# A change to a kernel

A Trainium2 kernel in raw Bass. Each change is traced through the code before it is run; then its result is given, and at the end why.

## The inputs

From the reference program:

~~~python
D_MODEL = 2048
BATCH = 1
SEQ = 256
DEPTH = 1
CHUNK = 64
N_META = 16
Q_BLOCK = 128
N_BRANCH = 2
BRANCH_WIDTH = D_MODEL // 2
HD_A = 128
H_A = BRANCH_WIDTH // HD_A
KV_A = H_A // 2
ROT_A = HD_A // 4
H_IDX = D_MODEL // 128
D_IDX = 64
ROT_IDX = D_IDX // 4
TOPK_MAX = 256
DK_B = 128
H_B = BRANCH_WIDTH // DK_B
DV_B = BRANCH_WIDTH // H_B
ROPE_THETA = 500000.0
EPS = 1e-6
SPLIT_SIZES = (H_A * HD_A, KV_A * HD_A, KV_A * HD_A, BRANCH_WIDTH,
               H_IDX * D_IDX, D_IDX, H_IDX,
               H_B * DK_B, H_B * DK_B, H_B * DV_B, BRANCH_WIDTH,
               N_BRANCH * D_MODEL)
N_IN = sum(SPLIT_SIZES)
GRID_W = 64
HEAD_DIM = 128
N_Q_HEADS = 8
N_KV_HEADS = 2
Q_PER_KV = N_Q_HEADS // N_KV_HEADS
ATTN_W = N_Q_HEADS * HEAD_DIM
KV_W = N_KV_HEADS * HEAD_DIM
ROPE_THETA_2 = 10000.0
HYENA_W = D_MODEL - ATTN_W
HYENA_GROUPS = 8
HYENA_ORDER = 2
SHORT_TAPS = 3
FILTER_EMB = 33
FILTER_HIDDEN = 64
DECAY_TARGET = 1e-2
FAST_DECAY_PCT = 0.3
def setup_inputs(seed=0):
    out = dict(first_inputs(seed))
    for name, value in second_inputs(seed + 1).items():
        if name != "x":
            out[name + "_2"] = value
    return out
def setup_inputs(seed=0):
    import zlib
    import numpy as np
    out = dict(_drawn_inputs(seed))
    spreads = {}
    factors = {'hgrn_lb_logits': 8.0,
     'norm_g': 3.246,
     'q_norm_g': 8.0,
     'k_norm_g': 8.0,
     'idx_k_norm_g': 5.973,
     'hgrn_out_norm_g': 17.35,
     'b_gate_2': 64.0,
     'hy_conv_b_2': 52.792,
     'flt_b1_2': 64.0,
     'flt_b2_2': 64.0,
     'flt_b3_2': 64.0,
     'flt_freq_2': 64.0,
     'q_norm_g_2': 37.091,
     'k_norm_g_2': 28.661,
     'mix_norm_g_2': 2.901,
     'flt_w1_2': 8.0,
     'flt_w2_2': 8.0,
     'flt_w3_2': 8.0,
     'flt_w4_2': 8.0,
     'ffn_norm_g_2': 8.0}
    for name, (base, spread) in spreads.items():
        noise = np.random.default_rng([zlib.crc32(name.encode()), seed]).standard_normal(out[name].shape)
        drawn = base * np.exp(spread * noise) if base else spread * noise
        out[name] = __import__('jax').numpy.asarray(drawn.astype(out[name].dtype))
    for name, factor in factors.items():
        out[name] = (out[name] * factor).astype(out[name].dtype)
    return out
~~~

## The kernel

This version passes the check below. Parts that the changes do not touch are left out, as marked.

~~~python
import math
from contextlib import ExitStack
import numpy as np
import concourse.bass as bass
from concourse import mybir
F32 = mybir.dt.float32
F32R = mybir.dt.float32r
I32 = mybir.dt.int32
ALU = mybir.AluOpType
ACT = mybir.ActivationFunctionType
AX_X = mybir.AxisListType.X
P = 128
D = 2048
T = 256
NT = T // P
META = 16
TM = META + T
KEYS = ((0, 72), (72, 72), (144, 128))
KT = D // P
W = 512
EPS = 1e-6
BW = D // 2
BKT = BW // P
HA, KVA, HD = 8, 4, 128
HI, DI = 16, 64
TOPK = 64
CHUNK = 64
# ... lines 28 to 33 stand in the diff
C_WI, C_QB, C_FB, C_IB, C_ZB, C_GATES = 4160, 4176, 5200, 6224, 7248, 8272
HQ2, HKV2 = 8, 2
U_W = 3 * BW
PROJ2_W = U_W + BW + 2 * HKV2 * HD
FEATS, HID = 33, 64
D_FF = 5632
FKT = D_FF // P
GRID_W = 64
NEG, TAKEN, BIG = -2.0e38, -3.0e38, 1.0e30
ROUND = 12582912.0
PI_1 = 3.140625
PI_2 = float((np.array([math.pi - PI_1], np.float32).view(np.uint32) & np.uint32(0xFFFFF000)).view(np.float32)[0])
PI_3 = float(np.float32(math.pi - PI_1 - PI_2))
def hybrid_layers(nc, a, out):
    ctx = ExitStack()
    with ctx:
        base = 4224
        spot = [base]
        def at(name, shape, dt, offset):
            return nc.alloc_sbuf_tensor_at(name, shape, dt, offset=offset)
        def place(name, shape, dt=F32):
            t = at(name, shape, dt, spot[0])
            spot[0] += -(-4 * int(np.prod(shape[1:])) // 32) * 32
            return t
        raw = place("raw", [P, 4, 4, W])
# ... lines 59 to 66 stand in the diff
        vec_a = place("vec_a", [P, 96])
        vec_b = place("vec_b", [P, 74])
        vec_c = place("vec_c", [P, 37])
        g_q = place("g_q", [P, HD])
        g_k = place("g_k", [P, HD])
        g_i = place("g_i", [P, DI])
        g_o = place("g_o", [P, HD])
        g_q2 = place("g_q2", [P, HD])
        g_k2 = place("g_k2", [P, HD])
        rope_a = place("rope_a", [P, NT, 2, ROT_A // 2])
        rope_am = place("rope_am", [META, 2, ROT_A // 2])
        rope_i = place("rope_i", [P, NT + 1, 2, ROT_I // 2])
        rope_2 = place("rope_2", [P, NT, 2, 2, 32])
        masks_at = spot[0]
        masks = place("masks", [P, LEVELS + 1, P], I32)
        ones = place("ones", [P, 1])
        ms = place("ms", [P, 16])
        rt = place("rt", [P, 16])
        rs = place("rs", [P, 16])
        nw = place("nw", [P, 16])
        rx = place("rx", [P, 4])
        sm = place("sm", [P, 3, 4])
        lb = place("lb", [P, 3, HB])
        feat_sum = place("feat_sum", [P, P])
        w1_hi = place("w1_hi", [P, FEATS + 1], F32R)
        w1_lo = place("w1_lo", [P, FEATS])
        inv_norm = place("inv_norm", [P, BKT])
        top8 = place("top8", [P, 8])
        stage_g = place("stage_g", [P, P])
        vec_g = place("vec_g", [P, 32])
        rsb = place("rsb", [P, TM])
        rope_at = spot[0]
        rope_q = place("rope_q", [P, NT, 4, ROT_A // 2])
        rope_k = place("rope_k", [P, NT, 4, ROT_A // 2])
        rope_km = place("rope_km", [META, 4, ROT_A // 2])
        rsq = place("rsq", [P, 2, NT, 4])
        gcol = place("gcol", [P, 1])
# ... lines 104 to 118 stand in the diff
        y_at = spot_at(y0, FAR)
        y_hi = at("y_hi", [P, 2, BKT, T], F32R, y_at)
        y_lo = at("y_lo", [P, 2, BKT, T], F32R, y_at + 16 * KB)
        kw_raw = at("kw_raw", [P, KT, DI + HI], F32, y0)
        kw_hi = at("kw_hi", [P, KT, DI + HI], F32R, y0 + 5 * KB)
        kw_lo = at("kw_lo", [P, KT, DI + HI], F32R, y0 + 10 * KB)
        mg = at("mg", [P, KT, META], F32, y0 + 20 * KB)
        kwt = at("kwt", [DI + HI, TM], F32, y0 + 15 * KB)
        sqj = at("sqj", [P, P], F32, y0 + 31 * KB + 512)
        xt = at("xt", [P, NT, D], F32, d0)
        xm = at("xm", [META, D], F32, d0 + 16 * KB)
        junk = at("junk", [P, D], F32, d0 + 32 * KB)
        stage_a = at("stage_a", [96, P], F32, d0 + 40 * KB)
        stage_b = at("stage_b", [74, P], F32, d0 + 41 * KB)
        stage_c = at("stage_c", [37, P], F32, d0 + 42 * KB)
        z = at("z", [P, NT, D], F32, d0)
        sq = at("sq", [P, W], F32, x1_at + 13 * KB)
        v = at("v", [P, len(KEYS), KVA * HD], F32, d0 + 16 * KB)
        fbt = at("fbt", [P, HB, TM], F32, d0 + 21 * KB + 512)
        ib = at("ib", [P, NT, BW], F32, d0 + 30 * KB)
        ibm = at("ibm", [META, BW], F32, d0 + 38 * KB)
        FM_SLOTS = 3
        ibt = at("ibt", [P, FM_SLOTS, TM], F32, d0 + 42 * KB)
# ... lines 142 to 154 stand in the diff
        qt = at("qt", [P, HA, T], F32, a0)
        kt = at("kt", [P, KVA, TM], F32, a0 + 8 * KB)
        qit = at("qit", [P, HI // 2, T], F32, a0 + 14 * KB)
        kit = at("kit", [P, TM], F32, a0 + 22 * KB)
        wi = at("wi", [P, NT, HI], F32, a0 + 24 * KB + 512)
        s0 = a0 + 24 * KB + 640
        score = at("score", [P, NT, TM], F32, s0)
        relu = at("relu", [P, 2, 2 * TM], F32, s0 + 2176)
        logit = at("logit", [P, 2, TM], F32, s0 + 2176)
        silu_a = at("silu_a", [P, BW], F32, a0 + 18 * KB)
        prob = at("prob", [P, 2, TM], F32, s0 + 2 * 2176)
        pt = at("pt", [P, 2, 3, P], F32, a0 + 14 * KB)
        g0 = a0
        forget = at("forget", [P, 4, TM], F32, g0)
        back = at("back", [P, 4, TM], F32, g0 + 4352)
        hkey = at("hkey", [P, 4, TM], F32, g0 + 2 * 4352)
        hq = at("hq", [P, 4, T], F32, g0 + 3 * 4352)
        ql = at("ql", [P, 4, T], F32, g0 + 3 * 4352 + 4096)
# ... lines 173 to 179 left out
        sg = at("sg", [P, 2, NT, W], F32, d0 + 38 * KB)
        sg_early = at("sg_early", [P, 2, 2, NT, W], F32, x1_at)
        mt = at("mt", [P, NT, W], F32, d0 + 46 * KB)
        junk2 = at("junk2", [P, D], F32, h_at)
        x1t = at("x1t", [P, 4, 2, 4, T], F32R, d0)
        filt = at("filt", [P, 2, 4, W], F32, d0 + 60 * KB)
        f_arg = at("f_arg", [P, P], F32, d0)
        f_n = at("f_n", [P, P], F32, d0 + 512)
        f_m = at("f_m", [P, P], F32, d0 + 1024)
        f_r = at("f_r", [P, P], F32, d0 + 1536)
        f_h = at("f_h", [P, P], F32, d0 + 2048)
        f_w2 = at("f_w2", [P, P], F32, d0 + 2560)
        f_w3 = at("f_w3", [P, P], F32, d0 + 3072)
        f_w4 = at("f_w4", [P, 2 * BW], F32, d0 + 4 * KB)
        decay = at("decay", [P, NT, BW], F32, d0 + 12 * KB)
        taps = at("taps", [P, 2, NT, BW], F32, d0 + 20 * KB)
        absd = at("absd", [P, 2, NT, BW], F32, d0 + 36 * KB)
        t_cos = at("t_cos", [P, 2, P], F32, d0 + 76 * KB)
# ... lines 198 to 204 stand in the diff
        uq = at("uq", [P, 2, NT, W], F32, h_at + 8 * KB)
        zt = at("zt", [P, NT, BW], F32, h_at + 8 * KB)
        sq2 = at("sq2", [P, W], F32, h_at + 16 * KB)
        u = at("u", [P, 2, 2, T], F32, d0 + 32 * KB)
        dgm = at("dgm", [P, T], F32, d0 + 46 * KB)
        onesm = at("onesm", [P, P], F32, d0 + 47 * KB)
        ukv = at("ukv", [P, NT, W], F32, d0 + 40 * KB)
        kt2 = at("kt2", [P, HKV2, T], F32, d0 + 44 * KB)
        p2 = at("p2", [P, 2, 2, T], F32, d0 + 46 * KB)
        pt2 = at("pt2", [P, 2, 2, NT, P], F32, d0 + 50 * KB)
        spec = at("spec", [P, 4, W], F32, d0 + 48 * KB)
# ... lines 216 to 222 stand in the diff
        mt2 = at("mt2", [P, 4, T], F32, h_at + 16 * KB)
        hid = at("hid", [P, FKT, T], F32, d0)
        hid_junk = at("hid_junk", [P, D], F32, d0)
        st_at = spot_at(d0 + 76 * KB, FAR)
        st_hi = at("st_hi", [P, 2, 4, T], F32R, d0 + 44 * KB + FAR - PHASE)
        st_lo = at("st_lo", [P, 2, 4, T], F32R, st_at)
        gact = at("gact", [P, 4, T], F32, d0 + 60 * KB)
        hact = at("hact", [P, 4, T], F32, d0 + 64 * KB)
        dg2 = at("dg2", [P, T], F32, d0 + 68 * KB)
        onesq2 = at("onesq2", [P, P], F32, d0 + 70 * KB)
        zf = at("zf", [P, 3, 3, P], F32, x1_at)
        prod = at("prod", [P, 3, P], F32, x1_at + 4608)
        rest = at("rest", [P, 3, P], F32, x1_at + 6144)
        part = at("part", [P, 3, P], F32, x1_at + 7680)
        names = ["total", "shift", "lost", "lost2"]
        gp = {n: at(n, [P, P], F32, x1_at + 9216 + 512 * i) for i, n in enumerate(names)}
        ps = [ctx.enter_context(nc.psum_tensor(f"ps{i}", [P, W], F32)) for i in range(8)]
        def sem(name):
# ... lines 241 to 397 left out
        CHUNK_OF = {c[0]: n for n, c in enumerate(CHUNKS)}
# ... lines 399 to 402 left out
        CHUNKS2 = [U_W, U_W + W, U_W + BW] + [W * i for i in U_ORDER]
# ... lines 404 to 412 left out
        FM = [n for n, c in enumerate(CHUNKS) if c[2]]
# ... lines 414 to 434 left out
        H_BANK = [2 + k % 6 for k in range(KT)]
        IDX_AT = QI_AT[1] + 7
        IDX_UNITS = [(0, list(range(e + 6 * u, min(e + 6 * u + 6, HI), 2))) for u in range(3) for e in range(2)] \
            + [(1, [h]) for h in range(HI)]
# ... lines 439 to 459 left out
        assert HG_AT[0] >= ZB_AT + 4 and TOP_AT[1] + 8 < ATT_AT + 2 * HA and HG_END[1] + 10 <= 8 * Q_P1
# ... lines 461 to 494 left out
        def turned_operand(e):
            def part(w):
                hi, lo = [x1t[:, w // 2, i, 2 * (w % 2):2 * (w % 2) + 2, :] if e in (1, 2)
                          else (hf_hi, hf_lo, mg_hi, mg_lo)[i + 2 * (e == 0)][:, 2 * w:2 * w + 2, :] for i in range(2)]
                rows = [lo[:, x, :] for x in range(2)]
                if w == 0 and e:
                    rows = [x1t_first[x][:, :] if e in (1, 2) else hf_first[:, x, :] for x in range(2)]
                return hi, lo, rows
            return part
        def x1_low(k):
            return x1t_first[k][:, :] if k < 2 else x1t[:, k // 4, 1, k % 4, :]
# ... lines 506 to 515 left out
        def _(sp):
# ... lines 517 to 543 left out
            sp.dma_start(kw_raw[:, :, :], tile_rows(w_in, 0, D, slice(C_KI, C_KI + DI + HI))).then_inc(kw_in, 16)
            def load_halves(q, w, c0):
                for s in range(4):
                    sp.wait_ge(split_lo, 8 * q + 2 * s - 6)
                    sp.dma_start(raw[:, s, :, :].rearrange("p k (e n) -> p (k e) n", e=2),
                                 tile_rows(w, (s % 2) * BW, BW, slice(c0 + (s // 2) * T, c0 + (s // 2) * T + T))
                                 ).then_inc(raw_in[s], 16)
            for q, (c0, width, m) in enumerate(CHUNKS):
# ... lines 552 to 566 left out
            def load_branches2(j):
                for s in range(4):
# ... lines 569 to 571 left out
                    sp.dma_start(raw[:, s, :, :].rearrange("p k (e n) -> p (k e) n", e=2),
                                 tile_rows(w, 0, BW, slice(c0, c0 + T))).then_inc(raw_in[s], 16)
# ... lines 574 to 588 left out
            with sp.Fori(0, D_FF // W) as j:
                for i, w in enumerate((a["w_ffn_gate_2"][0], a["w_ffn_up_2"][0])):
                    for s in range(4):
                        sp.wait_ge(split_lo, 8 * (Q_FFN + i + 2 * j) + 2 * s - 6)
                        sp.dma_start(raw[:, s, :, :].rearrange("p k (e n) -> p (k e) n", e=2),
                                     tile_rows(w, (s // 2) * BW, BW, bass.ds(j * W + (s % 2) * T, T))
# ... lines 595 to 598 left out
            for s in range(4):
                q = Q_DOWN + FKT // 4 - 1
                sp.wait_ge(split_lo, 8 * q + 2 * s - 6)
                sp.dma_start(raw[:, s, :, :].rearrange("p (k e) n -> p k (e n)", e=2),
                             tile_rows(a["w_ffn_down_2"][0], D_FF - 4 * P + (s % 2) * 2 * P, 2 * P,
                                       slice((s // 2) * BW, (s // 2) * BW + BW))).then_inc(raw_in[s], 16)
# ... lines 605 to 611 left out
        def _(pool):
# ... lines 613 to 627 left out
            for half in range(2):
                lo, hi = HID * half, HID * half + HID
                stage_loads.append((stage_c[0:FEATS, lo:hi], a["flt_w1_2"][0]))
                for i, n in enumerate(("flt_b1_2", "flt_b2_2", "flt_b3_2", "flt_freq_2")):
                    stage_loads.append((stage_c[FEATS + i:FEATS + i + 1, lo:hi], a[n]))
            stage_loads.append((stage_g[0:32, :], a["b_gate_2"].rearrange("o (k p) -> (o k) p", p=P)))
            const_loads = [
# ... lines 635 to 640 left out
                (g_i[:, :], a["idx_k_norm_g"].broadcast_to([P, DI])),
# ... lines 642 to 649 left out
            assert len(later_loads) == N_LATER
            assert len(const_loads) == N_CONSTS and len(stage_loads) == N_STAGES
# ... lines 652 to 673 left out
            for g in range(FEATS // 3):
# ... lines 675 to 678 left out
                for n, (o, x, y, op) in enumerate((
# ... lines 680 to 689 left out
                for k in range(3):
                    for n, (o, x, y, op) in enumerate((
# ... lines 692 to 713 left out
        def _(act):
# ... lines 715 to 736 left out
            def keep_h_hi(k):
                act.wait_ge(h_turned, k + 1)
                act.activation(h_hi[:, k, META:TM], ps[H_BANK[k]][:, 0:T], ACT.Copy, scale=vec_a[:, k:k + 1]
# ... lines 740 to 747 left out
            def keep_turned_hi(g):
                for e in range(4):
                    for w, (at_slot, bank) in enumerate(TURNS[e]):
# ... lines 751 to 780 left out
            def keep_chunk(n):
# ... lines 782 to 788 left out
                elif c0 < C_KI:
                    dst = [qi[:, b, c0 - C_QI:c0 - C_QI + W] for b in range(NT)]
                elif c0 < C_FB:
                    dst = [qb[:, b, c0 - C_QB:c0 - C_QB + W] for b in range(NT)]
                elif c0 < C_GATES:
                    dst = [z[:, b, BW + c0 - C_ZB:BW + c0 - C_ZB + W] for b in range(NT)]
# ... lines 795 to 804 left out
                for b, d in enumerate(dst):
                    ins = act.activation(d, ps[3 * (n % 2) + b][:, 0:width], func, scale=rx[:, b:b + 1])
                ins.then_inc(chunk_kept, 1)
            def keep_units(g):
                for n in FM_BACK:
                    c0 = CHUNKS[n][0]
                    for u in range(4):
                        if g == 8 * n + 3 + 4 * (u // 2) + FM_COPY + 2 * (u % 2):
# ... lines 813 to 820 left out
                            to, to_m = {C_KA: (ka, kam), C_IB: (ib, ibm)}[first]
# ... lines 822 to 826 left out
            def squares(heads):
                act.wait_ge(rs_ready, n_roots[0])
                for i, (p, src, col) in enumerate(heads):
# ... lines 830 to 836 left out
            def square_step(g):
# ... lines 838 to 842 left out
                for b in range(NT):
                    if g == KA_AT - 1 + b:
                        act.wait_ge(fm_back, 4)
                        squares([(P, ka[:, b, x * HD:(x + 1) * HD], 4 * b + x) for x in range(KVA)]
                                + [(META, kam[:, x * HD:(x + 1) * HD], 8 + x) for x in range(KVA) if b])
# ... lines 848 to 850 left out
            def attention_step(g):
                for b in range(3):
                    if g == KA_AT + 1 + b:
                        act.wait_ge(rs_ready, n_roots[0])
                        for h in range(KVA):
                            cols = slice(h * HD, (h + 1) * HD)
                            x = kam[:, cols] if b == 2 else ka[:, b, cols]
# ... lines 858 to 860 left out
                for p, e in enumerate(QT_AT):
# ... lines 862 to 864 left out
                for h, e in enumerate(KT_AT):
# ... lines 866 to 896 left out
                for b in range(NT):
                    if g == ZA_AT + 2 * b:
# ... lines 899 to 902 left out
                        act.activation(silu_a[:, :], z[:, b, 0:BW], ACT.Sigmoid).then_inc(za_sig, 1)
                    if g == ZB_AT + 2 * b:
# ... lines 905 to 908 left out
                        act.activation(silu_a[:, :], z[:, b, BW:D], ACT.Sigmoid).then_inc(zb_sig, 1)
            def hgrn_step(g, half):
# ... lines 911 to 932 left out
                for c in range(NT):
                    if e == 7 + 2 * c:
                        act.wait_ge(hb_kept, 2 * half + c + 1)
                        squares([(P, qb[:, c, (4 * half + i) * HD:(4 * half + i + 1) * HD], 4 * c + i) for i in range(4)])
# ... lines 937 to 941 left out
            def branch_step(g):
                if 2 <= g < KT // 2:
                    for k in (2 * g, 2 * g + 1):
                        keep_h_hi(k)
                if g == META_AT + 2:
                    act.wait_ge(meta_stage, 2)
                    act.activation(h_hi[:, :, 0:META], mg[:, :, :], ACT.Copy).then_inc(meta_stage, 1)
# ... lines 949 to 951 left out
                if g == KW_AT + 3:
                    act.wait_ge(kw_stage, 3)
                    act.activation(kwt[:, :], ps[2][0:DI + HI, 0:TM], ACT.Copy).then_inc(kw_stage, 1)
# ... lines 955 to 967 left out
                if g == KWT_AT + 2:
                    act.wait_ge(kw_stage, 5)
                    for i in range(3):
                        p = META if i == 2 else P
                        ins = act.activation(kiw[0:p, i, :], ps[5][0:p, i * (DI + HI):(i + 1) * (DI + HI)],
# ... lines 973 to 982 left out
            def keep_y_hi(g):
                for i, (at_slot, bank) in enumerate(YT):
# ... lines 985 to 988 left out
            for n, (c0, width, m) in enumerate(CHUNKS):
# ... lines 990 to 1041 left out
            def attention2_step(g):
                for i in range(2):
                    for b in range(NT):
                        if g == QN2_AT[i] - 1 + b:
                            squares([(P, uq[:, i, b, x * HD:(x + 1) * HD], 4 * b + x) for x in range(4)])
                    if g == QN2_AT[i]:
                        root(P, 8)
                    if g == QT2_AT[i] + 2:
                        act.wait_ge(qk_turned, i + 1)
                        for p in range(2):
                            x = 4 * i + 2 * p
                            ins = keep_bank(qt2[:, x:x + 2, :].rearrange("p h t -> p (h t)"), 6 + p)
                        ins.then_inc(qk_kept, 1)
                if g == KN2_AT - 1:
                    squares([(P, ukv[:, b, x * HD:(x + 1) * HD], 2 * b + x) for b in range(NT) for x in range(HKV2)])
                if g == KN2_AT:
                    root(P, 4)
                if g == KT2_AT + 2:
                    act.wait_ge(qk_turned, 3)
                    keep_bank(kt2[:, :, :].rearrange("p h t -> p (h t)"), 6).then_inc(qk_kept, 1)
                i, r = divmod(g - ATT2_AT - 7, 3)
# ... lines 1063 to 1069 stand in the diff
                if r == 0 and 0 <= i < 8:
                    act.wait_ge(prob_turned, base_i + i + 1)
                    if i >= 2:
                        act.wait_ge(o_prod, base_i + i - 1)
                    keep_bank(pt2[:, i % 2, :, :, :].rearrange("p h k n -> p (h k n)"),
                              ATT2_BANK[i % 3]).then_inc(pt_kept, 1)
                i, r = divmod(g - ATT2_AT - 2, 3)
                if r == 0 and 0 <= i < 8:
                    act.wait_ge(logit_max, base_i + i + 1)
                    if i >= 2:
                        act.wait_ge(prob_turned, base_i + i - 1)
                    b, h = i // 4, 2 * (i % 4)
                    for x in range(2):
                        c = 2 * (i % 2) + x
                        ins = act.activation(p2[:, i % 2, x, :], ps[ATT2_BANK[i % 3]][:, x * T:(x + 1) * T], ACT.Exp,
                                             bias=sm[:, 0, c:c + 1], scale=rsq[:, h // 4, b, h % 4 + x:h % 4 + x + 1],
                                             accum_out=sm[:, 1, c:c + 1])
                    ins.then_inc(prob_ready, 1)
            def hyena_step(g):
                for v, e in enumerate(U_AT):
# ... lines 1090 to 1107 left out
                if 0 <= w < 4:
                    act.wait_ge(z_turned, 4)
                    for i in (2 * w, 2 * w + 1):
                        act.activation(ut[:, 2 * BKT + i, :], ut[:, 2 * BKT + i, :], ACT.Copy,
                                       scale=vec_a[:, 64 + i:65 + i]).then_inc(z_biased, 1)
                for i in range(4):
                    if g == ZS_AT[i] + 2:
# ... lines 1115 to 1117 left out
                        act.activation(even[:, :], ps[ZS_BANK[i][0]][:, :], ACT.Copy).then_inc(z_even, 1)
# ... lines 1119 to 1187 left out
        def _(dve):
# ... lines 1189 to 1210 left out
            def keep_turned_lo(g):
                for e in range(4):
                    for w, (at_slot, bank) in enumerate(TURNS[e]):
                        if g == at_slot + 2:
                            hi, lo, rows = turned_operand(e)(w)
                            dve.wait_ge(turn_hi, 8 * e + w + 1)
                            if e == 2 and w == 0:
                                for x in range(2):
                                    ins = dve.tensor_tensor(rows[x], merged2[:, x, :], hi[:, x, :].bitcast(F32), ALU.subtract)
                            elif e == 2:
                                ins = dve.tensor_tensor(lo, merged2[:, 2 * w:2 * w + 2, :], hi.bitcast(F32), ALU.subtract)
                            elif e % 2 == 0:
                                ins = dve.tensor_tensor(lo, ps[bank][:, :].rearrange("p (k t) -> p k t", t=T),
                                                        hi.bitcast(F32), ALU.subtract)
                            else:
                                for x in range(2):
                                    c = 16 * (1 + e // 2) + 2 * w + x
                                    ins = dve.scalar_tensor_tensor(rows[x], ps[bank][:, x * T:(x + 1) * T],
                                                                   vec_a[:, c:c + 1], hi[:, x, :].bitcast(F32),
# ... lines 1230 to 1241 left out
            dve.tensor_copy(vec_a[:, 0:KT], ps[1][:, 0:KT]).then_inc(vec_kept, 1)
            dve.wait_ge(vec_kept, 1)
            def keep_h_lo(k):
                dve.wait_ge(h_hi_kept, k + 1)
                dve.scalar_tensor_tensor(h_lo[:, k, META:TM], ps[H_BANK[k]][:, 0:T], vec_a[:, k:k + 1],
                                         h_hi[:, k, META:TM].bitcast(F32), ALU.mult, ALU.subtract).then_inc(h_lo_kept, 1)
# ... lines 1248 to 1280 left out
            kam_h = kam[:, :].rearrange("p (h d) -> p h d", d=HD)
            qi_h = qi[:, :, :].rearrange("p b (h d) -> p b h d", d=DI)
# ... lines 1283 to 1300 left out
            def norm_step(g):
                if g == KI_AT:
                    dve.wait_ge(kw_stage, 6)
                    head_norm(kiw[:, :, 0:DI], P, NT + 1, DI, g_i)
# ... lines 1305 to 1309 left out
                if g == KI_AT + 2:
                    for i in range(2):
                        dve.tensor_copy(ki2[:, :, i, :], kiw[:, :, 0:DI])
                    dve.tensor_scalar(wi[:, :, :], kiw[:, 0:NT, DI:DI + HI], HI ** -0.5 * DI ** -0.5, None,
# ... lines 1314 to 1342 left out
                for b in range(NT):
                    if g == KA_AT + 3 + b:
                        dve.wait_ge(k_scaled, b + 1)
                        rotate_gained(ka_h[:, b, :, :], P, KVA, rope_k[:, b], (k_ready, b + 1))
                if g == KA_AT + 5:
                    dve.wait_ge(k_scaled, 3)
                    rotate_gained(kam_h, META, KVA, rope_km, (k_ready, 3))
            def select_step(g):
                u = g - IDX_AT - 2
                if 0 <= u < len(IDX_UNITS):
# ... lines 1353 to 1355 left out
                    for x, h in enumerate(heads):
                        src = relu[:, u % 2, x * nk:(x + 1) * nk]
                        added = unit_heads_before(u) + x
                        if added % HI == 0:
# ... lines 1360 to 1365 left out
                for b in range(NT):
# ... lines 1367 to 1370 left out
                    if slot == 0:
                        dve.wait_ge(idx_acc, HI * (b + 1))
# ... lines 1373 to 1381 left out
            def softmax_step(g):
# ... lines 1383 to 1405 left out
                for b in range(NT):
                    if g == ZA_AT + 2 * b:
                        dve.wait_ge(za_sig, 2 * b + 1)
                        dve.tensor_tensor(z[:, b, 0:BW], z[:, b, 0:BW], silu_a[:, :], ALU.mult).then_inc(za_sig, 1)
                    if g == OA_AT + b:
                        dve.wait_ge(za_sig, 4)
                        dve.wait_ge(o_kept, NT * HA)
                        dve.tensor_tensor(z[:, b, 0:BW], z[:, b, 0:BW], oa[:, b, :], ALU.mult).then_inc(ya_ready, 1)
                    if g == ZB_AT + 2 * b:
                        dve.wait_ge(zb_sig, 2 * b + 1)
                        dve.tensor_tensor(z[:, b, BW:D], z[:, b, BW:D], silu_a[:, :], ALU.mult).then_inc(zb_sig, 1)
                    if g == ZB_AT + 2 * b + 1:
                        dve.wait_ge(zb_sig, 2 * b + 2)
                        dve.wait_ge(later_in, 16 * N_LATER)
                        zb_h = z[:, b, BW:D].rearrange("p (h d) -> p h d", d=HD)
                        link(dve.tensor_tensor(zb_h, zb_h, g_o[:, :].unsqueeze(1).broadcast_to([P, HB, HD]), ALU.mult))
            def hgrn_step(g, half):
# ... lines 1423 to 1477 left out
                if e >= 8 and r == 1 and lev <= LEVELS:
                    n = 2 ** (lev - 1)
                    lo = 0 if 2 ** lev <= META else META
                    kk = (TM - lo) // (2 * n)
                    f4 = forget[:, :, lo:TM].rearrange("p h (k s n) -> p h k s n", s=2, n=n)
                    b4 = back[:, :, lo:TM].rearrange("p h (k s n) -> p h k s n", s=2, n=n)
# ... lines 1484 to 1501 left out
                for c in range(NT):
                    if e == 6 + 2 * c:
                        dve.wait_ge(hb_prod, 2 * half + c + 1)
                        dve.tensor_copy(qb[:, c, half * W:half * W + W], ps[6 + c][:, :]).then_inc(hb_kept, 1)
                if e == 9:
                    dve.wait_ge(squared, (3 + half + 1) * NT)
                    rstd(P, 8, HD)
                    for c in range(NT):
                        for i in range(4):
                            cols = slice((h0 + i) * HD, (h0 + i + 1) * HD)
                            zz = z[:, c, BW + (h0 + i) * HD:BW + (h0 + i + 1) * HD]
                            ins = dve.scalar_tensor_tensor(zz, qb[:, c, cols], rs[:, 4 * c + i:4 * c + i + 1], zz,
                                                           ALU.mult, ALU.mult)
                    ins.then_inc(y_ready, 1)
            def branch_step(g):
                if 2 <= g < KT // 2:
                    for k in (2 * g, 2 * g + 1):
                        keep_h_lo(k)
                if g == META_AT + 2:
                    dve.wait_ge(meta_stage, 1)
                    dve.tensor_tensor(mg[:, :, :], ps[2][:, 0:KT * META].rearrange("p (k t) -> p k t", t=META),
                                      vec_a[:, 0:KT].unsqueeze(2).broadcast_to([P, KT, META]),
                                      ALU.mult).then_inc(meta_stage, 1)
                if g == META_AT + 3:
                    dve.wait_ge(meta_stage, 3)
                    dve.tensor_tensor(h_lo[:, :, 0:META], mg[:, :, :], h_hi[:, :, 0:META].bitcast(F32),
# ... lines 1528 to 1532 left out
                if g == VEC_AT + 2:
                    for i, (bank, c0, dst, first, n) in enumerate(((6, 0, vec_a, KT, 96), (7, 0, vec_b, 0, 74),
# ... lines 1535 to 1561 left out
                if g == TAB_AT:
                    half = ROT_A // 2
                    for tab, out, gain, p in ((rope_a, rope_q, g_q, P), (rope_a, rope_k, g_k, P)):
                        for j, (cs, gs) in enumerate(((0, 0), (1, 1), (0, 1), (1, 0))):
# ... lines 1566 to 1568 left out
                if g == TAB_AT + 1:
                    half = ROT_A // 2
                    for j, (cs, gs) in enumerate(((0, 0), (1, 1), (0, 1), (1, 0))):
# ... lines 1572 to 1603 left out
            def keep_y_lo(g):
                for i, (at_slot, bank) in enumerate(YT):
# ... lines 1606 to 1611 left out
            for n, (c0, width, m) in enumerate(CHUNKS):
# ... lines 1613 to 1651 left out
            def filter_step(g):
# ... lines 1653 to 1688 left out
                if g == SPEC_AT + 3:
                    for r in range(2):
                        for j, (cs, gs) in enumerate(((0, 0), (1, 1), (0, 1), (1, 0))):
# ... lines 1692 to 1708 left out
                if g == SPEC_AT + 1:
                    dve.wait_ge(f_norm, 1)
                    dve.reciprocal(inv_norm[:, :], ps[2][:, 0:BKT]).then_inc(inv_kept, 1)
# ... lines 1712 to 1762 left out
            def attention2_step(g):
# ... lines 1764 to 1768 left out
                            rstd(P, 8, HD)
                            dve.tensor_scalar(rsq[:, i, :, :], rs[:, 0:8].rearrange("p (b h) -> p b h", b=NT),
                                              float(HD) ** -0.5, None, ALU.mult).then_inc(rsq_ready, 1)
                            dve.wait_ge(rsq_ready, NT + i + 1)
                        if g == QN2_AT[i] + 2 * b + 2:
                            rotate2_gained(x, 4, b, (rot_ready, 2 * i + b + 1))
                for b in range(NT):
                    x = ukv[:, b, 0:HKV2 * HD].rearrange("p (h d) -> p h d", d=HD)
                    if g == KN2_AT + 2 * b:
                        if b == 0:
                            dve.wait_ge(squared, 7 * NT + 1)
                            rstd(P, 4, HD)
                        scale_heads(x, P, HKV2, 2 * b, g_k2)
                    if g == KN2_AT + 2 * b + 1:
                        rotate2(x, HKV2, b, (rot_ready, 4 + b + 1))
                i, r = divmod(g - ATT2_AT - 7, 3)
                if r == 0 and 0 <= i < 8:
                    b, h = i // 4, 2 * (i % 4)
# ... lines 1787 to 1793 stand in the diff
                    c = slice(2 * (i % 2), 2 * (i % 2) + 2)
                    dve.wait_ge(prob_ready, base_i + i + 1)
                    link(dve.reciprocal(sm[:, 2, c], sm[:, 1, c]))
                    dve.tensor_tensor(p2[:, i % 2, :, :], p2[:, i % 2, :, :],
                                      sm[:, 2, c].unsqueeze(2).broadcast_to([P, 2, T]), ALU.mult).then_inc(p2_ready, 1)
                i, r = divmod(g - ATT2_AT - 2, 3)
                if r == 0 and 0 <= i < 8:
                    c = slice(2 * (i % 2), 2 * (i % 2) + 2)
                    dve.wait_ge(logit_prod, base_i + i + 1)
                    link(dve.tensor_reduce(sm[:, 2, c], ps[ATT2_BANK[i % 3]][:, :].rearrange("p (h t) -> p h t", t=T),
                                           AX_X, ALU.max))
                    b, h = i // 4, 2 * (i % 4)
                    dve.scalar_tensor_tensor(sm[:, 0, c], sm[:, 2, c], -1.0, rsq[:, h // 4, b, h % 4:h % 4 + 2],
                                             ALU.mult, ALU.mult).then_inc(logit_max, 1)
            def hyena_step(g):
                if g == ROW2_AT:
                    dve.memset(onesm[:, :], 1.0)
                    for b in range(NT):
                        ins = dve.tensor_scalar(dgm[:, b * P:(b + 1) * P], ident[:, :], rx[:, b:b + 1], None, ALU.mult)
# ... lines 1813 to 1817 left out
                for v, e in enumerate(U_AT):
# ... lines 1819 to 1838 left out
                if g == Z_AT:
                    dve.wait_ge(u_conv, 16)
                    dve.tensor_tensor(ut[:, 2 * BKT:, :], ut[:, 2 * BKT:, :], ut[:, BKT:2 * BKT, :],
                                      ALU.mult).then_inc(z_ready, 1)
                for i in range(4):
                    if g == ZX_AT[i]:
# ... lines 1845 to 1847 left out
                        dve.tensor_tensor(zx[:, part, 0, :], even[:, :], odd, ALU.add)
                        a_, b_ = ((odd, even[:, :]), (even[:, :], odd))[1 - part]
# ... lines 1850 to 1877 left out
                for r in range(4):
                    if g == YH_AT[r] + 4:
# ... lines 1880 to 1885 left out
                        for x in range(2):
                            i = 2 * r + x
                            cols = slice(x * T, (x + 1) * T)
                            dve.scalar_tensor_tensor(tmp[:, cols].rearrange("p (n s) -> p s n", s=2),
                                                     ps[6 + r % 2][:, cols].rearrange("p (s n) -> p s n", s=2),
                                                     inv_norm[:, i:i + 1],
                                                     ut[:, 2 * BKT + i, :].rearrange("p (n s) -> p s n", s=2),
# ... lines 1893 to 2031 left out
        def _(pe):
            def product(dst, left, w_h, w_l, first, last):
                hi, lo = left
                pe.matmul(dst, hi, w_h, start=first, stop=False)
                pe.matmul(dst, hi, w_l, start=False, stop=False)
                return pe.matmul(dst, lo, w_h, start=False, stop=last)
# ... lines 2038 to 2042 left out
            def by_tile(q, h, k0, moving, dsts, last):
                pe.wait_ge(split_hi, 8 * q + h + 1)
                for e in range(4):
                    for x in range(2):
                        w_h = w_hi[:, h % 4, e // 2, (e % 2) * T + x * P:(e % 2) * T + (x + 1) * P]
                        for i, part in enumerate(moving(k0 + e)):
                            pe.matmul(dsts[x], w_h, part, start=(k0 + e == 0 and i == 0), stop=False)
                pe.wait_ge(split_lo, 8 * q + h + 1)
                for e in range(4):
                    for x in range(2):
                        w_l = w_lo[:, h % 4, e // 2, (e % 2) * T + x * P:(e % 2) * T + (x + 1) * P]
                        ins = pe.matmul(dsts[x], w_l, moving(k0 + e)[0], start=False, stop=(k0 + e == last))
                ins.then_inc(half_done, 1)
            def turn_step(g):
                for e, src in enumerate((merged, x1, merged2, x1)):
                    for w, (at_slot, bank) in enumerate(TURNS[e]):
# ... lines 2059 to 2085 left out
            def chunk(q, halves, left, dsts, width=W, step=None, new=None, fresh=False):
                n = 2 * len(halves)
                for x, h in enumerate(halves):
# ... lines 2089 to 2095 left out
                    if first_step:
                        for e in range(2):
                            pe.wait_ge(h_lo_kept, e + 1)
                            pe.wait_ge((first_lo, split_lo)[e], 1)
                            for i, dst in enumerate(dsts):
                                ins = product(dst, left(e, i), w_hi[:, 0, e, 0:width], w_lo[:, 0, e, 0:width],
                                              e == 0, False)
                    else:
                        pe.wait_ge(split_hi, 8 * q + h + 1)
                        for e in range(2):
                            k = 2 * x + e
                            for i, dst in enumerate(dsts):
                                by_high(dst, left(k, i), w_hi[:, h % 4, e, 0:width], k == 0)
                        pe.wait_ge(split_lo, 8 * q + h + 1)
                        for e in range(2):
                            k = 2 * x + e
                            for i, dst in enumerate(dsts):
# ... lines 2113 to 2119 left out
            def h_moving(k):
                return h_hi[:, k, :], h_lo[:, k, :]
            def chunk_fm(q, step):
                for h in range(8):
# ... lines 2124 to 2130 left out
                    by_tile(q, h, 4 * (h % 4), h_moving, [ps[3 * half + x][:, 0:TM] for x in range(2)], KT - 1)
                    step(8 * q + h)
                    turn_step(8 * q + h)
            def turn_units(g):
                for n in FM_BACK:
                    c0 = CHUNKS[n][0]
                    for u in range(4):
                        if g == 8 * n + 3 + 4 * (u // 2) + FM_TURN + 2 * (u % 2):
# ... lines 2139 to 2146 left out
                            if c0 == C_VA:
                                for b, (k, n_k) in enumerate(KEYS):
# ... lines 2149 to 2156 left out
            def h_tile(k, i):
                cols = slice(0, META) if i == 2 else slice(META + i * P, META + (i + 1) * P)
                return h_hi[:, k, cols], h_lo[:, k, cols]
# ... lines 2160 to 2177 left out
            pe.transpose(ps[1][:, 0:KT], stage_a[0:KT, :], ident[0:KT, 0:KT]).then_inc(vec_turned, 1)
# ... lines 2179 to 2183 left out
            def attention_step(g):
# ... lines 2185 to 2192 left out
                for x in range(2):
                    if g == QI_AT[x] + 2:
                        pe.wait_ge(qi_ready, NT * x + NT)
                        pe.wait_ge(qi_kept, 1) if x else pe.wait_ge(rsb_kept, 1)
                        for i in range(4):
                            for b in range(NT):
                                c = (i % 2) * T + b * P
                                ins = pe.transpose(ps[6 + i // 2][:, c:c + P],
                                                   qi[:, b, (4 * x + i) * P:(4 * x + i + 1) * P], ident[:, :])
                        ins.then_inc(qi_turned, 1)
                u = g - IDX_AT
                if 0 <= u < len(IDX_UNITS) and u % 2 == 0:
# ... lines 2205 to 2211 left out
                    for x in range(len(heads)):
                        for e in range(2):
                            h = IDX_UNITS[u + e][1][x]
                            rows = slice(e * DI, e * DI + DI)
# ... lines 2216 to 2219 left out
                for p, at_slot in enumerate(QT_AT):
# ... lines 2221 to 2230 left out
                for h, at_slot in enumerate(KT_AT):
                    if g == at_slot:
# ... lines 2233 to 2240 left out
                        pe.transpose(bank[:, 0:META], kam[:, h * HD:(h + 1) * HD], ident[0:META, 0:META])
# ... lines 2242 to 2246 left out
                if r == 0 and 0 <= i < NT * HA:
# ... lines 2248 to 2251 left out
                    for k, (_k0, n_k) in enumerate(KEYS[0:2 + b]):
# ... lines 2253 to 2255 left out
                if r == 0 and 0 <= i < NT * HA:
                    bank = ps[ATT_BANK[i % 4]]
                    pe.wait_ge(prob_ready, i + 1)
                    for k, (k0, n_k) in enumerate(KEYS[0:2 + i // HA]):
                        ins = pe.transpose(bank[0:n_k, k * P:(k + 1) * P], prob[:, i % 2, k0:k0 + n_k], ident[:, :])
# ... lines 2261 to 2273 left out
            def hgrn_step(g, half):
# ... lines 2275 to 2278 left out
                if e == 4:
# ... lines 2280 to 2284 left out
                    for i in range(2):
                        for x in range(2):
                            for b in range(NT):
                                h = h0 + 2 * i + x
                                ins = pe.transpose(ps[6 + i][:, x * T + b * P:x * T + (b + 1) * P],
                                                   qb[:, b, h * HD:(h + 1) * HD], ident[:, :])
# ... lines 2291 to 2341 left out
            def y_step(g):
                for i, (at_slot, bank) in enumerate(YT):
                    if g == at_slot:
# ... lines 2345 to 2354 left out
                        for e in range(2):
                            k = 2 * (i % 4) + e
                            for b in range(NT):
                                c = (i // 4) * BW + k * P
# ... lines 2359 to 2361 left out
            def branch_step(g):
                y_step(g)
                if g < KT // 2 - 2:
                    for k in (2 * g + 4, 2 * g + 5):
                        turn_h(k)
                if g == META_AT:
                    pe.wait_ge(meta_in, 16)
                    pe.wait_ge(h_lo_kept, KT - 3)
                    for k in range(KT):
# ... lines 2371 to 2373 left out
                if g == KW_AT:
                    pe.wait_ge(kw_stage, 2)
                    pe.wait_ge(meta_stage, 4)
                    for k in range(KT):
                        ins = product(ps[2][0:DI + HI, 0:TM], (kw_hi[:, k, :], kw_lo[:, k, :]), h_hi[:, k, :],
                                      h_lo[:, k, :], k == 0, k == KT - 1)
                    ins.then_inc(kw_stage, 1)
                if g == KWT_AT:
                    pe.wait_ge(kw_stage, 4)
                    pe.wait_ge(vec_kept, 4)
                    n = DI + HI
# ... lines 2385 to 2401 left out
            for n, (c0, width, m) in enumerate(CHUNKS):
# ... lines 2403 to 2411 left out
            def filter_step(g):
# ... lines 2413 to 2430 left out
                if g == SPEC_AT - 1:
# ... lines 2432 to 2434 left out
                    for i in range(BKT):
# ... lines 2436 to 2527 left out
            def hyena_step(g):
# ... lines 2529 to 2532 left out
                if 0 <= w < 4:
# ... lines 2534 to 2537 left out
                    for x in range(4):
                        i = 4 * (w % 2) + x
                        src = ut[:, 2 * BKT + i, :].rearrange("p (n s) -> p s n", s=2)[:, b, :]
# ... lines 2541 to 2556 left out
                            pe.wait_ge(u_conv, 24)
                        if r >= 2:
                            pe.wait_ge(y_done, r - 1)
                        for x in range(2):
                            i = (2 * r + x) % 4
                            for b in range(NT):
                                for part in range(2):
                                    ins = pe.matmul(ps[6 + r % 2][:, x * T + b * P:x * T + (b + 1) * P],
                                                    spec[:, 2 * part + b, i * P:(i + 1) * P],
                                                    (i_cos, i_sin)[part][:, b, :], start=(part == 0), stop=(part == 1))
                        ins.then_inc(yh_prod, 1)
            def chunk_wide(q, h, k0, moving, banks, last, step=None):
                by_tile(q, h, k0, moving, [ps[bank][:, 0:T] for bank in banks], last)
                if step is not None:
                    step(8 * q + h)
                turn_step(8 * q + h)
            def x1_moving(k):
                return x1t[:, k // 4, 0, k % 4, :], x1_low(k)
# ... lines 2575 to 2581 stand in the diff
                    half = h // 4
                    if h % 4 == 0:
                        if c:
                            pe.wait_ge(gate_biased, 2 * c - 1 + half)
                        else:
                            pe.wait_ge(u_turned, 11 + half)
                    chunk_wide(q, h, 4 * (h % 4), x1_moving, (3 * (1 - half), 3 * (1 - half) + 1), KT - 1, branch2_step)
            def branches2(q):
                j = P_QUAD.index(q)
                pe.wait_ge(yh_lo_kept, 4)
                for h in range(8):
                    i, half = h // 4, h // 2 % 2
                    if h % 2 == 0 and 4 * j + h // 2 >= 2:
                        pe.wait_ge(br_half, 4 * j + h // 2 - 1)
                    chunk_wide(q, h, 4 * (h % 2), (yh_moving, ya_moving)[i], ((2, 5), (6, 7))[half], BKT - 1)
            def chunk_u(n, step):
                q, m = Q_PROJ2 + n, n - 3
                for h in range(8):
# ... lines 2600 to 2605 left out
                    by_tile(q, h, 4 * (h % 4), x1_moving, [ps[3 * (1 - half) + x][:, 0:T] for x in range(2)], KT - 1)
# ... lines 2607 to 2629 left out
            def chunk_ff(q, banks, new=None, step=None):
                for h in range(8):
                    if new is not None:
                        turned(new, 2 * (2 * (h // 4) + h % 2) + 1)
                    by_tile(q, h, 8 * (h // 4) + 4 * (h % 2), ht_moving,
                            [ps[banks[2 * (h // 2 % 2) + x]][:, 0:T] for x in range(2)], KT - 1)
# ... lines 2636 to 2695 left out
def constants():
# ... lines 2697 to 2717 left out
    at = np.arange(T, dtype=f)
# ... lines 2719 to 2727 left out
    hi = ((u + np.uint32(0x7FF) + ((u >> np.uint32(12)) & np.uint32(1))) & np.uint32(0xFFFFF000)).view(f)
    parts = np.stack([feats, hi, feats - hi], axis=0)[:, order]
    parts = parts.reshape(3, 2, P, FEATS // 3, 3).transpose(3, 1, 4, 0, 2)
    c["c_features"] = np.ascontiguousarray(parts.reshape(2 * FEATS // 3, 9 * P))
    deltas = np.abs(np.linspace(math.log(1e-2) / 1.5, math.log(1e-2) / 0.3, BW, dtype=f))
# ... lines 2733 to 2758 left out
~~~

## The check

Each version is built for the chip and then run in the instruction-level simulator with its race detector on. The run must end, and the outputs must be finite and agree with the reference within bounds. A version can fail by a data race, a semaphore race, a deadlock, NaN or inf, wrong values, a read of memory that it has not written, or a refusal by the build. The simulator fills memory that was never written with NaN and refuses most reads of bytes that still belong to an earlier tile.

## Change 1, to the kernel above

~~~diff
--- before.py
+++ after.py
@@ -28,6 +28,7 @@
 ROT_A, ROT_I = HD // 4, DI // 4
 THETA_1, THETA_2 = 500000.0, 10000.0
 HB = 8
+H_ROW = 320
 N_FIRST, N_STAGES, N_CONSTS, N_LATER = 2, 19, 7, 5
 LEVELS = 7
 C_QA, C_KA, C_VA, C_ZA, C_QI, C_KI = 0, 1024, 1536, 2048, 3072, 4096
@@ -59,8 +60,8 @@
         w_hi = place("w_hi", [P, 4, 2, W], F32R)
         w_lo = place("w_lo", [P, 4, 2, W], F32R)
         h_at = spot[0]
-        h_hi = place("h_hi", [P, KT, TM], F32R)
-        h_lo = place("h_lo", [P, KT, TM], F32R)
+        h_size = KT * H_ROW * 4
+        spot[0] += 2 * h_size
         x1_at = spot[0]
         x1 = place("x1", [P, NT, D])
         ident = place("ident", [P, P])
@@ -104,15 +105,17 @@
         LINE, PHASE, FAR = 256, 64, 128
         def spot_at(x, phase):
             return x + (phase - x) % LINE
+        h_hi, h_lo = (at(f"h_{n}", [P, KT, H_ROW], F32R, spot_at(h_at, PHASE) + i * h_size)[:, :, 0:TM]
+                      for i, n in enumerate(("hi", "lo")))
         d0 = spot[0] + (PHASE - spot[0]) % LINE
         KB = 1024
-        y0 = d0 + 56 * KB
-        assert y0 + 34 * KB <= nc.sbuf_usable_end, (y0 + 34 * KB, nc.sbuf_usable_end)
+        y0 = d0 + 53 * KB + 256
+        assert y0 + 32 * KB + 256 <= nc.sbuf_usable_end, (y0 + 32 * KB, nc.sbuf_usable_end)
         f_at = h_at + (PHASE - h_at) % LINE
         hf_hi = at("hf_hi", [P, KT, T], F32R, f_at)
         hf_lo = at("hf_lo", [P, KT, T], F32R, f_at + 17 * KB)
         hf_first = at("hf_first", [P, 2, T], F32R, spot_at(d0 + 72 * KB, FAR))
-        x1t_first = [at(f"x1t_first{k}", [P, T], F32R, spot_at(x, FAR)) for k, x in enumerate((f_at + 32 * KB, rope_at))]
+        x1t_first = [at(f"x1t_first{k}", [P, T], F32R, spot_at(x, FAR)) for k, x in enumerate((h_at + 38 * KB + 256, rope_at))]
         mg_hi = at("mg_hi", [P, KT, T], F32R, spot_at(f_at, FAR))
         mg_lo = at("mg_lo", [P, KT, T], F32R, spot_at(f_at + 16 * KB, FAR))
         assert f_at + 33 * KB <= x1_at
@@ -142,13 +145,13 @@
         kvt = at("kvt", [P, FM_SLOTS, TM], F32, d0 + 34 * KB)
         dg = at("dg", [P, TM], F32, d0 + 31 * KB)
         onesq = at("onesq", [P, P], F32, d0 + 33 * KB)
-        qb = at("qb", [P, NT, BW], F32, d0 + 46 * KB)
+        qb = at("qb", [P, NT, BW], F32, d0 + 45 * KB + 256)
         qa = at("qa", [P, NT, HA * HD], F32, d0 + 22 * KB)
         oa = at("oa", [P, NT, HA * HD], F32, d0 + 22 * KB)
         ka = at("ka", [P, NT, KVA * HD], F32, d0 + 38 * KB)
-        kam = at("kam", [META, KVA * HD], F32, d0 + 54 * KB)
-        qi = at("qi", [P, NT, HI * DI], F32, d0 + 46 * KB)
-        k0 = d0 + 43 * KB
+        kam = at("kam", [META, KVA * HD], F32, x1_at + 11 * KB)
+        qi = at("qi", [P, NT, HI * DI], F32, d0 + 45 * KB + 256)
+        k0 = d0 + 42 * KB + 512
         kiw = at("kiw", [P, NT + 1, DI + HI], F32, k0)
         ki2 = at("ki2", [P, NT + 1, 2, DI], F32, k0 + 960)
         a0 = y0
@@ -198,7 +201,7 @@
         t_sin = at("t_sin", [P, 2, P], F32, d0 + 78 * KB)
         i_cos = at("i_cos", [P, 2, P], F32, d0 + 56 * KB)
         i_sin = at("i_sin", [P, 2, P], F32, d0 + 58 * KB)
-        even = at("even", [P, W], F32, d0 + 88 * KB)
+        even = at("even", [P, W], F32, h_at + 36 * KB + 256)
         zx = at("zx", [P, 2, 2, W], F32, d0 + 40 * KB)
         ut = at("ut", [P, 3 * BKT, T], F32, h_at)
         qt2 = at("qt2", [P, HQ2, T], F32, h_at)
@@ -216,7 +219,7 @@
         sg2 = at("sg2", [P, 2, 2, NT, W], F32, d0 + 32 * KB)
         ft = at("ft", [P, 2, W], F32, masks_at)
         rope_q2 = at("rope_q2", [P, NT, 2, 4, 32], F32, masks_at)
-        ya_hi = at("ya_hi", [P, BKT, T], F32R, d0 + 80 * KB)
+        ya_hi = [at(f"ya_hi{i}", [P, BKT // 2, T], F32R, x) for i, x in enumerate((d0 + 80 * KB, f_at + 32 * KB))]
         ya_lo = at("ya_lo", [P, BKT, T], F32R, f_at + 24 * KB)
         yh = at("yh", [P, 2, 2, BKT // 2, T], F32R, d0 + 60 * KB)
         merged2 = at("merged2", [P, KT, T], F32, h_at)
@@ -1063,7 +1066,7 @@
                 if r == 0 and 0 <= i < 8:
                     b, h = i // 4, 2 * (i % 4)
                     act.wait_ge(o_prod, base_i + i + 1)
-                    act.activation(ya_hi[:, h:h + 2, b * P:(b + 1) * P],
+                    act.activation(ya_hi[h // 4][:, h % 4:h % 4 + 2, b * P:(b + 1) * P],
                                    ps[ATT2_BANK[i % 3]][:, 0:2 * P].rearrange("p (h t) -> p h t", t=P),
                                    ACT.Copy).then_inc(ya_hi_kept, 1)
                 i, r = divmod(g - ATT2_AT - 5, 3)
@@ -1787,7 +1790,7 @@
                     dve.wait_ge(ya_hi_kept, i + 1)
                     dve.tensor_tensor(ya_lo[:, h:h + 2, b * P:(b + 1) * P],
                                       ps[ATT2_BANK[i % 3]][:, 0:2 * P].rearrange("p (h t) -> p h t", t=P),
-                                      ya_hi[:, h:h + 2, b * P:(b + 1) * P].bitcast(F32),
+                                      ya_hi[h // 4][:, h % 4:h % 4 + 2, b * P:(b + 1) * P].bitcast(F32),
                                       ALU.subtract).then_inc(ya_lo_kept, 1)
                 i, r = divmod(g - ATT2_AT - 3, 3)
                 if r == 0 and 0 <= i < 8:
@@ -2575,7 +2578,7 @@
             def yh_moving(k):
                 return yh[:, k // 4, 0, k % 4, :], yh[:, k // 4, 1, k % 4, :]
             def ya_moving(k):
-                return ya_hi[:, k, :], ya_lo[:, k, :]
+                return ya_hi[k // 4][:, k % 4, :], ya_lo[:, k, :]
             def gate2(q):
                 c = GATE_QUAD.index(q)
                 for h in range(8):
~~~

### Trace

1. The hunks, in order.
 - `H_ROW = 320` is added.
 - `h_hi`/`h_lo` leave `place`; `2 * h_size` is reserved instead.
 - `h_hi`, `h_lo` become views `[:, :, 0:TM]` of 320-column rows, `y0` moves to `d0 + 53 * KB + 256` with a new assert, and `x1t_first[0]` moves.
 - `qb`, `qi`, `kam` and `k0` move.
 - `even` moves to `h_at + 36 * KB + 256`.
 - `ya_hi` becomes a list of two tensors.
 - The ACT write, the DVE read and `ya_moving` index that list.
 - No PSUM bank, semaphore or wait is changed.

2. Base addresses. `raw` is 32768 bytes, `w_hi` and `w_lo` 16384 each, so `h_at` = 4224 + 65536 = 69760. `h_size` = 16·320·4 = 20480, so `x1_at` = 110720 (formerly 104576, a rise of 6144). 69760 mod 256 is 128, so `spot_at(h_at, PHASE)` = 69952. `h_hi` spans 69952 to 90432 and `h_lo` 90432 to 110912. Does `h_lo` run 192 bytes into `x1`? The last row starts at 90432 + 15·1280 = 109632 and its view holds 272·4 = 1088 bytes, so it ends at 110720, which is `x1_at` exactly. The overlapping pad is never accessed through the view.

3. Is the view legal for its uses? `h_hi[:, k, META:TM]`, `h_lo[:, :, 0:META]` and `h_hi[:, k, cols]` each slice an AP further, as `lo[:, x, :]` in `turned_operand` does. Matmul operands stay unit-step within a row; partitions still come from dim 0. `spot_at` is defined just above, and the `place` lines between use neither name.

4. The total. From `x1_at`: `x1` ends at 127104, `ident` 127616, the three `vec` tensors 128480, the gains 131296, the four rope tables 132896, `masks` 136992. `ones` to `lb` end at 137472, `feat_sum` to `top8` at 138368, `stage_g`, `vec_g` and `rsb` at 140096 (`rope_at`), the rest at 141472. `d0` = 141632 (mod 256 is 64). `y0` = 141632 + 54528 = 196160 and the asserted end is 229184. Formerly `d0` = 135488 and the end was 227648. The Trainium skill gives 224 KiB = 229376 physical bytes and about 208 KiB usable after scratch. The old end already lies above 208 KiB counted from zero, so that figure does not set this program's `sbuf_usable_end`. The value is not printed; 229184 is 192 bytes below the physical end, so a refusal is possible but not shown.

5. Do the buffers on `y0` fit in 32 KiB + 256? `y_at` = `y0` + 64, and `y_lo` ends at `y0` + 64 + 32768, inside. `sqj` ends at 32 KiB. `s0` is `y0` + 25216 and `prob` ends 6528 later, at 31744. `ql` ends at 17152 + 4096 = 21248. Lines 173 to 179 are left out. Other high offsets: `st_lo` ends at `d0` + 84 KiB + 64 = 227712 and `ya_hi[0]` at 227648, both below 229184.

6. The lowered `y0` against its neighbours. `qb` and `qi` are 8 KiB from `d0` + 45.25 KiB and end at `d0` + 53.25 KiB, exactly `y0`. Below them, `ibt` is 3·1088 = 3264 bytes from 42 KiB, ending at 46272 against `qb` at 46336. `kiw` and `ki2` take 960 + 1536 from 43520 and end at 46016. `stage_c` is 512 bytes from 42 KiB and ends exactly at `k0`; `ka` ends at 42 KiB.

7. `spec` occupies `d0` + 48 to 56 KiB and now meets `y_hi` from 53.3 KiB. Can `spec` be written while `y_hi` is read? The names and their shared SPEC phase suggest `t_cos` and `t_sin` at 76 to 79 KiB serve that transform, and these lie inside the `y` range both before and after, which suggests that `y` must already be dead. The consuming lines are left out. `decay`, `taps` and `absd` end at 52 KiB and do not meet it. `pt2` reaches 54 KiB but belongs to second-layer attention.

8. `sg` spans `d0` + 38 to 46 KiB. Formerly `qb` began at 46 KiB; now the last 768 bytes of `sg` (slot 1, block 1) coincide with the first 768 of `qb`. Could a gate be written before the last `qb` read? That read is in DVE `hgrn_step`, `e == 9`, which increments `y_ready`. `HG_END[1] + 10 <= 8 * Q_P1` places HGRN's end before the first branch quad, and `sg_early` exists for gates computed earlier. The slot choice and waits of `sg` are left out. `mt` already shared `qb` at 46 KiB. No printed line orders the two wrongly, but this stays open.

9. `kam` now takes `x1_at` + 11264 to 13312. The pool scratch `gp` ends at 9216 + 4·512 = 11264, and `sq` starts at 13312. So `kam` fits between two concurrently usable buffers with no overlap. `sg_early` covers 16 KiB there, including `kam`. `kam` is last read by the PE transpose `bank[:, 0:META], kam[...]` at KT, ahead of attention. A later gate matmul completes after it, since the skill's TensorE page says MATMULs complete in program order, and the ACT gate write follows the matmul. This needs KT before the early gates; that schedule is not printed. `sq` also lies under `sg_early`.

10. The freed top of the h region. `ya_lo` is 94528 to 102720; `ya_hi[1]` is `f_at` + 32 KiB = 102720 to 106816; `even` is 106880 to 108928; `x1t_first[0]` is 108928 (already at phase 128) to 109952, below `x1_at`. All are disjoint. `ut` ends at 94336, below `ya_lo`. `mg_lo` runs 86400 to 102784 and shares 64 bytes with `ya_hi[1]`, but it is the first layer's output operand, and attention 2 depends on x1 made from it; `ya_lo` overlapped it already. `hf_lo` (87360 to 103744) is the FFN operand, after branch 2 has consumed `ya`. `x1t_first` no longer shares with `hf_lo`. Its first write follows the layer-1 projection reads of `h_lo`, as its old place in `h_lo` also required.

11. The list indexing. i = 0: h = 0, tensor 0, rows 0:2. i = 2: h = 4, tensor 1, rows 0:2. i = 7: h = 6, b = 1, tensor 1, rows 2:4. The ACT write, the DVE subtract and `ya_moving` (k = 0 to 7) all use `// 4` and `% 4`. `ya_hi_kept` still orders write and subtract. ACT reads PSUM and writes F32R in SBUF as before; each matmul row is one contiguous 256-column slice.

12. Weighing. The addresses meet to the byte: `h_lo`'s view at `x1_at`, `qb` at `y0`, `kam` between `gp` and `sq`, `k0` after `stage_c`. No fault is certain in the printed lines. The riskiest new access is the `sg` tail over `qb`; the line nearest to closing it is the assert on `HG_END[1] + 10 <= 8 * Q_P1`, with a race the likeliest failure if gate writes come earlier. The unprinted usable end is second. The forecast is that it passes.

Verdict before the run: it passes the check (chance of passing: 75 in 100).

### Result

The version passed the check. It also gave the right result on a Trainium2 chip.

## Why change 1 passed

A near version read memory that it had not written, or went out of bounds:

~~~text
RuntimeError: Attempt to read data for sbuf tensor x1t_first1_95 (id: 52) accessed memory that's potentially conflicting with
  - ya_hi0_192 (line 54, 
~~~

From that version to this one:

~~~diff
--- before.py
+++ after.py
@@ -97,4 +97,5 @@
         vec_g = place("vec_g", [P, 32])
         rsb = place("rsb", [P, TM])
+        rope_at = spot[0]
         rope_q = place("rope_q", [P, NT, 4, ROT_A // 2])
         rope_k = place("rope_k", [P, NT, 4, ROT_A // 2])
@@ -115,5 +116,5 @@
         hf_lo = at("hf_lo", [P, KT, T], F32R, f_at + 17 * KB)
         hf_first = at("hf_first", [P, 2, T], F32R, spot_at(d0 + 72 * KB, FAR))
-        x1t_first = [at(f"x1t_first{k}", [P, T], F32R, spot_at(x, FAR)) for k, x in enumerate((h_at + 38 * KB + 256, d0 + 83 * KB + 512))]
+        x1t_first = [at(f"x1t_first{k}", [P, T], F32R, spot_at(x, FAR)) for k, x in enumerate((h_at + 38 * KB + 256, rope_at))]
         mg_hi = at("mg_hi", [P, KT, T], F32R, spot_at(f_at, FAR))
         mg_lo = at("mg_lo", [P, KT, T], F32R, spot_at(f_at + 16 * KB, FAR))
~~~

The easiest place to break is the second element of `x1t_first`. `x1_low(1)` supplies it to `x1_moving`, and the `chunk_u` chunks that read `x1_moving` run with `branch2_step`, likely while attention 2 writes `ya_hi`.

Here it sits at `rope_at` = 140096. `spot_at` moves it to 140160, so it ends at 141184, below `d0` = 141632 and far from `ya_hi0` at `d0 + 80 * KB`. It covers `rope_q` past its first 64 bytes, all of `rope_k` and 64 bytes of `rope_km`, which the printed uses place in the first layer's rotations. `rsq`, which attention 2 needs, starts at 141376.

The near version put it at `d0 + 83 * KB + 512`, which becomes `d0` + 85568 and ends at `d0` + 86592. `ya_hi0` ends at `d0` + 86016, so 448 bytes were shared: row 3, columns 144 to 255, which the `h = 2`, `b = 1` write fills. The message names exactly this pair. The rule, from the stated check and the message, is that the simulator refuses most reads of a tensor from bytes that another tensor has since taken.

`rope_at` already stood in the kernel before the change. The change moves element 0 on that line and splits `ya_hi`. Element 0, at 108928 to 109952, is clear of `ya_hi[1]`, `even` and `x1`.

The trace in hindsight. Step 10 came nearest to the deciding fact: it cleared `x1t_first[0]`, `ya_hi[1]`, `ya_lo` and `even` by address. It stopped there and did not place `x1t_first[1]` at `rope_at` against `ya_hi[0]`, the pair that broke the near version; step 5 had only the end of `ya_hi[0]`.

Step 4's doubt about `sbuf_usable_end` is settled: the build took the assert. The open overlaps of steps 7, 8 and 9 (`spec` with `y_hi`, `sg` with `qb`, `kam` under `sg_early`) raised no fault in the simulator, and the chip run gave the right result. These three steps rested on left-out schedules and guesses from names.

To carry over. When buffers are repacked at hand-set offsets, compute the aligned start and end of each element of a list such as `x1t_first`, and check it against every buffer written before its last read.
